# Dummy warm-up matmuls on the Tensor engine ahead of its long waits, with the masks' load awaited before the loop

A Trainium2 kernel in raw Bass, reviewed for correctness before it was run.

## The reference

~~~python
import jax
import jax.numpy as jnp
from jax import lax
import numpy as np
D_MODEL = 1024
BATCH = 1
SEQ = 256
DEPTH = 2
D_FF = 2816
NORM_EPS = 1e-6
N_BRANCH = 3
RW_HEADS = 8
RW_HEAD_DIM = 64
RW_WIDTH = RW_HEADS * RW_HEAD_DIM
RW_DECAY_RANK = 64
RW_ICL_RANK = 64
RW_VRES_RANK = 32
RW_GATE_RANK = 128
RW_GN_EPS = 64e-5
CV_CHANNELS = 512
CONV_TAPS = 31
CV_LN_EPS = 1e-5
MLA_HEADS = 8
MLA_Q_RANK = 384
MLA_KV_RANK = 256
MLA_NOPE = 64
MLA_ROPE = 32
MLA_QK = MLA_NOPE + MLA_ROPE
MLA_V = 64
ROPE_THETA = 10000.0
Q_BLOCK = 128
RW_COLS = 3 * RW_WIDTH + 2 * RW_DECAY_RANK + 2 * RW_ICL_RANK + RW_GATE_RANK
CV_COLS = 2 * CV_CHANNELS
MLA_COLS = MLA_Q_RANK + MLA_KV_RANK + MLA_ROPE
GATE_COLS = N_BRANCH * D_MODEL
N_IN = RW_COLS + CV_COLS + MLA_COLS + GATE_COLS
kernel_name = 'hybrid_rwkv7_conformer_mla_encoder'
def rms_norm(x, g, eps=NORM_EPS):
    xf = x.astype(jnp.float32)
    y = xf * lax.rsqrt(jnp.mean(xf * xf, axis=-1, keepdims=True) + eps)
    return (y * g.astype(jnp.float32)).astype(x.dtype)
def layer_norm(x, g, b, eps):
    xf = x.astype(jnp.float32)
    mu = jnp.mean(xf, axis=-1, keepdims=True)
    xc = xf - mu
    var = jnp.mean(xc * xc, axis=-1, keepdims=True)
    y = xc * lax.rsqrt(var + eps) * g.astype(jnp.float32) + b.astype(jnp.float32)
    return y.astype(x.dtype)
def swiglu(x, w1, w3, w2):
    return (jax.nn.silu(x @ w1) * (x @ w3)) @ w2
def centred_shift_mix(p, mu):
    prev = jnp.pad(p[:, :-1], ((0, 0), (1, 0), (0, 0)))
    nxt = jnp.pad(p[:, 1:], ((0, 0), (0, 1), (0, 0)))
    return p + (0.5 * (prev + nxt) - p) * mu
def rwkv7_bidir_scan(r, w, k, v, a, b):
    def to_time_major(t):
        t = jnp.concatenate([t[:1], jnp.flip(t[1:], axis=2)], axis=0)
        return jnp.moveaxis(t, 2, 0)
    def step(state, inp):
        r_t, w_t, k_t, v_t, a_t, b_t = inp
        sa = jnp.einsum('dbhvk,dbhk->dbhv', state, a_t)
        state = (state * w_t[..., None, :] + sa[..., :, None] * b_t[..., None, :]
                 + v_t[..., :, None] * k_t[..., None, :])
        return state, jnp.einsum('dbhvk,dbhk->dbhv', state, r_t)
    xs = tuple(to_time_major(t) for t in (r, w, k, v, a, b))
    s0 = jnp.zeros(xs[0].shape[1:] + (RW_HEAD_DIM,), jnp.float32)
    _, out = lax.scan(step, s0, xs)
    out = jnp.moveaxis(out, 0, 2)
    return out[0] + jnp.flip(out[1], axis=1)
def rwkv7_branch(p, h, v_first, vres, mu, w0, w_up, a0, a_up, g_up, k_k, k_a, r_k,
                 gn_g, gn_b, w_branch):
    B, S, _ = p.shape
    H, N, C = RW_HEADS, RW_HEAD_DIM, RW_WIDTH
    p = centred_shift_mix(p, mu)
    o1 = 3 * C + 2 * RW_DECAY_RANK
    r, k, v, wd, ad, gd = jnp.split(p, [C, 2 * C, 3 * C, o1, o1 + 2 * RW_ICL_RANK], axis=-1)
    wd = jnp.tanh(wd.reshape(B, S, 2, RW_DECAY_RANK))
    ad = ad.reshape(B, S, 2, RW_ICL_RANK)
    w_log = -jax.nn.softplus(-(w0 + jnp.einsum('bsdr,drc->bsdc', wd, w_up)).astype(jnp.float32)) - 0.5
    decay = jnp.exp(-jnp.exp(w_log))
    icl = jax.nn.sigmoid((a0 + jnp.einsum('bsdr,drc->bsdc', ad, a_up)).astype(jnp.float32))
    g = jax.nn.sigmoid(gd) @ g_up
    if vres is None:
        v_first = v
    else:
        v0, v_down, v_up = vres
        nu = jax.nn.sigmoid(v0 + (h @ v_down) @ v_up)
        v = v + (v_first - v) * nu
    rf, kf, vf = (t.astype(jnp.float32) for t in (r, k, v))
    kk = (kf * k_k).reshape(B, S, H, N)
    kk = kk / jnp.maximum(jnp.linalg.norm(kk, axis=-1, keepdims=True), 1e-12)
    kk = kk.reshape(B, S, 1, C)
    k_dir = kf[:, :, None] * (1.0 + (icl - 1.0) * k_a)
    def heads(t):
        t = jnp.broadcast_to(t, (B, S, 2, C)).reshape(B, S, 2, H, N)
        return jnp.moveaxis(t, 2, 0)
    o = rwkv7_bidir_scan(heads(rf[:, :, None]), heads(decay), heads(k_dir),
                         heads(vf[:, :, None]), heads(-kk), heads(kk * icl))
    o = layer_norm(o, gn_g.reshape(H, N), gn_b.reshape(H, N), RW_GN_EPS)
    k_bonus = jnp.mean(k_dir, axis=2).reshape(B, S, H, N)
    bonus = jnp.sum(rf.reshape(B, S, H, N) * k_bonus * r_k, axis=-1, keepdims=True) * vf.reshape(B, S, H, N)
    o = (o + bonus).reshape(B, S, C).astype(h.dtype)
    return (o * g) @ w_branch, v_first
def conformer_conv_branch(p, dw_w, dw_b, ln_g, ln_b, w_branch):
    val, gate = jnp.split(p, 2, axis=-1)
    u = val * jax.nn.sigmoid(gate)
    half = CONV_TAPS // 2
    u = lax.conv_general_dilated(u, dw_w[:, None, :].astype(u.dtype), window_strides=(1,),
                                 padding=[(half, half)], dimension_numbers=('NWC', 'WIO', 'NWC'),
                                 feature_group_count=CV_CHANNELS) + dw_b
    u = jax.nn.silu(layer_norm(u, ln_g, ln_b, CV_LN_EPS))
    return u @ w_branch
def rope_angles(positions):
    inv = ROPE_THETA ** (-jnp.arange(0, MLA_ROPE, 2, dtype=jnp.float32) / MLA_ROPE)
    ang = positions.astype(jnp.float32)[..., None] * inv
    return jnp.cos(ang)[:, :, None, :], jnp.sin(ang)[:, :, None, :]
def apply_rope_tail(t, cos, sin):
    nope = t[..., :MLA_NOPE]
    rot = t[..., MLA_NOPE:].astype(jnp.float32)
    half = MLA_ROPE // 2
    x1, x2 = rot[..., :half], rot[..., half:]
    rot = jnp.concatenate([x1 * cos - x2 * sin, x2 * cos + x1 * sin], axis=-1)
    return jnp.concatenate([nope, rot.astype(t.dtype)], axis=-1)
def blocked_attention(q, k, v):
    B, S, H, Dq = q.shape
    nb = S // Q_BLOCK
    scale = Dq ** -0.5
    qb = jnp.moveaxis(q.reshape(B, nb, Q_BLOCK, H, Dq), 1, 0)
    def attend(q_blk):
        s = jnp.einsum('bqhd,bkhd->bhqk', q_blk, k).astype(jnp.float32) * scale
        pr = jax.nn.softmax(s, axis=-1).astype(v.dtype)
        return jnp.einsum('bhqk,bkhd->bqhd', pr, v)
    o = lax.map(attend, qb)
    return jnp.moveaxis(o, 0, 1).reshape(B, S, H, v.shape[-1])
def mla_branch(p, cos, sin, q_norm, w_uq, kv_norm, w_ukv, qk_q_g, qk_k_g, w_branch):
    B, S, _ = p.shape
    H = MLA_HEADS
    cq, ckv, k_rope = jnp.split(p, [MLA_Q_RANK, MLA_Q_RANK + MLA_KV_RANK], axis=-1)
    q = (rms_norm(cq, q_norm) @ w_uq).reshape(B, S, H, MLA_QK)
    kv = (rms_norm(ckv, kv_norm) @ w_ukv).reshape(B, S, H, MLA_NOPE + MLA_V)
    k_nope, v = kv[..., :MLA_NOPE], kv[..., MLA_NOPE:]
    k = jnp.concatenate([k_nope, jnp.broadcast_to(k_rope[:, :, None], (B, S, H, MLA_ROPE))], axis=-1)
    q = apply_rope_tail(rms_norm(q, qk_q_g), cos, sin)
    k = apply_rope_tail(rms_norm(k, qk_k_g), cos, sin)
    o = blocked_attention(q, k, v)
    return o.reshape(B, S, H * MLA_V) @ w_branch
def setup_inputs(seed: int = 0) -> dict:
    key = jax.random.key(seed)
    ks = iter(jax.random.split(key, 64))
    L = DEPTH
    def nrm(shape, scale):
        return jax.random.normal(next(ks), shape, jnp.float32) * scale
    def gain(shape):
        return 1.0 + nrm(shape, 0.02)
    D, F = D_MODEL, D_FF
    x = jax.random.normal(next(ks), (BATCH, SEQ, D), jnp.float32)
    positions = (jnp.arange(SEQ, dtype=jnp.int32)[None, :]
                 + jax.random.randint(next(ks), (BATCH, 1), 0, 1024, dtype=jnp.int32))
    return {
        'x': x,
        'positions': positions,
        'norm_ffn1': gain((L, D)),
        'ffn1_w1': nrm((L, D, F), D ** -0.5),
        'ffn1_w3': nrm((L, D, F), D ** -0.5),
        'ffn1_w2': nrm((L, F, D), F ** -0.5),
        'norm_mix': gain((L, D)),
        'w_in': nrm((L, D, N_IN), D ** -0.5),
        'rw_mu': jax.random.uniform(next(ks), (L, RW_COLS), jnp.float32),
        'rw_w0': jax.random.uniform(next(ks), (L, 2, RW_WIDTH), jnp.float32, -4.0, 0.0),
        'rw_w_up': nrm((L, 2, RW_DECAY_RANK, RW_WIDTH), 0.1),
        'rw_a0': nrm((L, 2, RW_WIDTH), 0.1),
        'rw_a_up': nrm((L, 2, RW_ICL_RANK, RW_WIDTH), 0.1),
        'rw_g_up': nrm((L, RW_GATE_RANK, RW_WIDTH), RW_GATE_RANK ** -0.5),
        'rw_k_k': 0.85 + nrm((L, RW_WIDTH), 0.05),
        'rw_k_a': 1.0 + nrm((L, RW_WIDTH), 0.05),
        'rw_r_k': nrm((L, RW_HEADS, RW_HEAD_DIM), 0.1),
        'rw_v0': nrm((L - 1, RW_WIDTH), 0.1),
        'rw_v_down': nrm((L - 1, D, RW_VRES_RANK), D ** -0.5),
        'rw_v_up': nrm((L - 1, RW_VRES_RANK, RW_WIDTH), RW_VRES_RANK ** -0.5),
        'rw_gn_g': gain((L, RW_WIDTH)),
        'rw_gn_b': nrm((L, RW_WIDTH), 0.02),
        'rw_w_branch': nrm((L, RW_WIDTH, D), RW_WIDTH ** -0.5),
        'cv_dw_w': nrm((L, CONV_TAPS, CV_CHANNELS), CONV_TAPS ** -0.5),
        'cv_dw_b': nrm((L, CV_CHANNELS), 0.02),
        'cv_ln_g': gain((L, CV_CHANNELS)),
        'cv_ln_b': nrm((L, CV_CHANNELS), 0.02),
        'cv_w_branch': nrm((L, CV_CHANNELS, D), CV_CHANNELS ** -0.5),
        'mla_q_norm': gain((L, MLA_Q_RANK)),
        'mla_w_uq': nrm((L, MLA_Q_RANK, MLA_HEADS * MLA_QK), MLA_Q_RANK ** -0.5),
        'mla_kv_norm': gain((L, MLA_KV_RANK)),
        'mla_w_ukv': nrm((L, MLA_KV_RANK, MLA_HEADS * (MLA_NOPE + MLA_V)), MLA_KV_RANK ** -0.5),
        'mla_qk_q_g': gain((L, MLA_QK)),
        'mla_qk_k_g': gain((L, MLA_QK)),
        'mla_w_branch': nrm((L, MLA_HEADS * MLA_V, D), (MLA_HEADS * MLA_V) ** -0.5),
        'w_o': nrm((L, D, D), D ** -0.5),
        'norm_ffn2': gain((L, D)),
        'ffn2_w1': nrm((L, D, F), D ** -0.5),
        'ffn2_w3': nrm((L, D, F), D ** -0.5),
        'ffn2_w2': nrm((L, F, D), F ** -0.5),
    }
def reference(x, positions,
              norm_ffn1, ffn1_w1, ffn1_w3, ffn1_w2,
              norm_mix, w_in,
              rw_mu, rw_w0, rw_w_up, rw_a0, rw_a_up, rw_g_up, rw_k_k, rw_k_a, rw_r_k,
              rw_v0, rw_v_down, rw_v_up, rw_gn_g, rw_gn_b, rw_w_branch,
              cv_dw_w, cv_dw_b, cv_ln_g, cv_ln_b, cv_w_branch,
              mla_q_norm, mla_w_uq, mla_kv_norm, mla_w_ukv, mla_qk_q_g, mla_qk_k_g, mla_w_branch,
              w_o,
              norm_ffn2, ffn2_w1, ffn2_w3, ffn2_w2):
    B, S, D = x.shape
    cos, sin = rope_angles(positions)
    splits = [RW_COLS, RW_COLS + CV_COLS, RW_COLS + CV_COLS + MLA_COLS]
    v_first = None
    for i in range(DEPTH):
        x = x + 0.5 * swiglu(rms_norm(x, norm_ffn1[i]), ffn1_w1[i], ffn1_w3[i], ffn1_w2[i])
        h = rms_norm(x, norm_mix[i])
        proj = h @ w_in[i]
        p_rw, p_cv, p_mla, p_gate = jnp.split(proj, splits, axis=-1)
        vres = None if i == 0 else (rw_v0[i - 1], rw_v_down[i - 1], rw_v_up[i - 1])
        y_rw, v_first = rwkv7_branch(p_rw, h, v_first, vres, rw_mu[i], rw_w0[i], rw_w_up[i],
                                     rw_a0[i], rw_a_up[i], rw_g_up[i], rw_k_k[i], rw_k_a[i],
                                     rw_r_k[i], rw_gn_g[i], rw_gn_b[i], rw_w_branch[i])
        y_cv = conformer_conv_branch(p_cv, cv_dw_w[i], cv_dw_b[i], cv_ln_g[i], cv_ln_b[i],
                                     cv_w_branch[i])
        y_mla = mla_branch(p_mla, cos, sin, mla_q_norm[i], mla_w_uq[i], mla_kv_norm[i],
                           mla_w_ukv[i], mla_qk_q_g[i], mla_qk_k_g[i], mla_w_branch[i])
        gates = jax.nn.sigmoid(p_gate).reshape(B, S, N_BRANCH, D)
        merged = gates[:, :, 0] * y_rw + gates[:, :, 1] * y_cv + gates[:, :, 2] * y_mla
        x = x + merged @ w_o[i]
        x = x + 0.5 * swiglu(rms_norm(x, norm_ffn2[i]), ffn2_w1[i], ffn2_w3[i], ffn2_w2[i])
    return x
_drawn_inputs = setup_inputs
def setup_inputs(seed=0):
    import zlib
    import numpy as np
    out = dict(_drawn_inputs(seed))
    spreads = {}
    factors = {'norm_ffn1': 4.245,
     'norm_mix': 3.114,
     'rw_a0': 3.82,
     'rw_k_k': 5.694,
     'rw_k_a': 2.671,
     'rw_v0': 6.962,
     'rw_gn_g': 8.0,
     'rw_gn_b': 6.997,
     'cv_dw_b': 3.376,
     'cv_ln_g': 5.386,
     'cv_ln_b': 6.257,
     'mla_q_norm': 8.0,
     'mla_kv_norm': 8.0,
     'mla_qk_q_g': 8.0,
     'mla_qk_k_g': 8.0,
     'norm_ffn2': 5.391}
    for name, (base, spread) in spreads.items():
        noise = np.random.default_rng([zlib.crc32(name.encode()), seed]).standard_normal(out[name].shape)
        drawn = base * np.exp(spread * noise) if base else spread * noise
        out[name] = jnp.asarray(drawn.astype(out[name].dtype))
    for name, factor in factors.items():
        out[name] = (out[name] * factor).astype(out[name].dtype)
    return out
~~~

## The kernel before

This version passed the check below.

Parts that the change does not touch are left out, as marked.

~~~python
import numpy as np
from contextlib import ExitStack
import concourse.bass as bass
import concourse.mybir as mybir
F = mybir.dt.float32
R = mybir.dt.float32r
BF = mybir.dt.bfloat16
ALU = mybir.AluOpType
ACT = mybir.ActivationFunctionType
AX = mybir.AxisListType
P = 128
D = 1024
S = 256
DEPTH = 2
FF = 2816
KC = D // P
NFF = FF // P
NT = S // P
C = 64
NCH = S // C
H = 8
HD = 64
RW = H * HD
RC = RW // P
CV = 512
TAPS = 31
HALF = TAPS // 2
QR, KVR, ROPE, NOPE = 384, 256, 32, 64
QK = NOPE + ROPE
QC, KVC = QR // P, KVR // P
NORM_EPS, GN_EPS, LN_EPS = 1e-6, 64e-5, 1e-5
DECAY = float(np.exp(-0.5))
SCALE = float(QK) ** -0.5
LEVELS = 6
N_RW, N_VD, N_MLA, N_CV = 15, 1, 6, 8
T_FFN1 = 0
T_MLA = T_FFN1 + 3 * NFF
T_CV = T_MLA + N_MLA
T_RW = T_CV + N_CV
T_VD = T_RW + N_RW
T_BR = T_VD + N_VD
T_WO = T_BR + 3 * (RC + KC)
T_FFN2 = T_WO + KC
T_END = T_FFN2 + 3 * NFF
NORM_BANK = 6
RAW, HL = 3, 3
FFN_BANKS = 6
TILES = -(-T_END // RAW) * RAW
DOWN_ENDS = [((c + 1) * NFF - 1) // KC for c in range(KC)]
ROPE_AT = 2
assert RAW == HL
SUMS = 32
CONV_TAPS = [(t, c) for a in (0, 2) for t in range(TAPS) for c in (a, a + 1)]
BRANCH_ORDER = (2, 1, 0)
RW_COLS, CV_COLS, MLA_COLS = 1920, 1024, 672
VEC = {}
NV = 0
# ... lines 58 to 64 left out
CST = {}
NC = 0
# ... lines 67 to 71 left out
NM = LEV + 2 * (LEVELS - 1) * C
MAGIC = 1.5 * 2.0 ** 23
PI_IN = float(np.nextafter(np.float32(np.pi), np.float32(0)))
# ... lines 75 to 81 left out
TWO_PI = two_pi_parts()
def constants():
# ... lines 84 to 91 left out
    put("ident64", np.tile(np.eye(C), (2, 1)))
# ... lines 93 to 107 left out
    two = lambda m: np.tile(m, (P // C, 1))
# ... lines 109 to 131 left out
    f[:, 0] = np.tile(freq, 2 * P // ROPE)
    put("freq", f)
    put("eps", np.tile(np.array([NORM_EPS, GN_EPS, LN_EPS, 0.0]), (P, 1)))
    return c, masks
PIECES = KC
PAIRS = RC
FILL_A = {"latent squares": 12, "latents normed": 24, "squares": 20, "inverse": 10, "turned": 12, "scored": 20}
for _p in range(PAIRS):
    FILL_A.update({("pair", _p): 8, ("turned pair", _p): 6, ("mixed pair", _p): 9 + _p % 2})
FILL_R = {"key sums": 8, "key inverse": 8, "values": 8}
# ... lines 142 to 178 left out
def program(nc, x, pos, stream, vecs, cst_in, msk_in, lora, wuq_in, wukv_in, out, known):
    ctx = ExitStack()
    with ctx:
        def sb(name, shape, dt=F):
            return ctx.enter_context(nc.sbuf_tensor(name, shape, dt))
        def sem(name):
            return ctx.enter_context(nc.semaphore(name))
        xT = sb("xT", [P, KC, S])
        h = sb("h", [P, KC, 2, S], R)
        with nc.sbuf_tensor("cvx", [P, KC, 2, S], F) as cvx:
# ... lines 189 to 198 left out
        gs = sb("gs", [P, 2, S])
        msk = sb("masks", [P, NM], BF)
        cst = sb("consts", [P, NC])
        vec_t = sb("vec_t", [P, NV])
# ... lines 203 to 207 left out
        ARENA = 26276 + RC * S
        with nc.sbuf_tensor("gg", [P, NFF, 2, S], R) as gg:
            pass
        arena = sb("arena", [P, ARENA])
        banks = ctx.enter_context(nc.psum_tensor("banks", [P, 8, 512], F))
# ... lines 213 to 241 left out
        MB = M0 + 6 * S + RC * (S + TAPS - 1) + Q1
# ... lines 243 to 252 left out
        vm = view(MB + 6 * Q1, NT, RW)
        prob = [view(o, 2, NT, S) for o in (MB + 4 * Q1, ARENA - 2 * Q1)]
        probT = [view(o, 2, NT, S) for o in (MB + 5 * Q1, ARENA - Q1)]
        rn8 = view(MB + 7 * Q1, 2, S)
# ... lines 257 to 276 left out
        MN = G1 + 4 * Q1 + 512
# ... lines 278 to 293 left out
        QUADS = range(2)
# ... lines 295 to 302 left out
        consts_in = sem("consts_in")
        masks_in = sem("masks_in")
        x_in = sem("x_in")
        pos_in = sem("pos_in")
# ... lines 307 to 320 left out
        def layers(eng):
            loop = eng.Fori(0, DEPTH)
            L = loop.__enter__()
# ... lines 324 to 347 left out
        def _(pool):
# ... lines 349 to 366 left out
            first_norm(0)
            pool.dma_start(msk[:, :], msk_in).then_inc(masks_in, 16)
            loop, L = layers(pool)
            pool.wait_ge(*vec.at(("g lo", 0, 2)))
            settled(pool)
            pool.dma_start(pos_i.bitcast(mybir.dt.int32), pos).then_inc(pos_in, 16)
            pool.dma_start(lo_w[:, :, :], lora[L]).then_inc(lora_in, 16)
            pool.dma_start(wuq, wuq_in[L]).then_inc(uk_in, 16)
            pool.dma_start(wukv, wukv_in[L]).then_inc(uk_in, 16)
            norm(1)
            pool.wait_ge(*vec.at(("rstd", 1)))
            settled(pool)
            for c in range(KC):
                nc.gpsimd.tensor_tensor(fsq[:, c, :], xT[:, c, :], rstd[:, 1, :], ALU.mult)\
                    .then_inc(*poo.mark(("x normed", c)))
            pool.wait_ge(*vec.at(("h lo", KC - 1)))
            settled(pool)
            nc.gpsimd.memset(upad[:, :, 0:HALF], 0.0).then_inc(*poo.mark("pad left"))
            nc.gpsimd.memset(upad[:, :, HALF + S:], 0.0).then_inc(*poo.mark("pad right"))
            pool.wait_ge(*act.at("cv mean"))
            settled(pool)
            for c in range(RC):
                nc.gpsimd.tensor_tensor(cvo[:, c, :], cvo[:, c, :], cv_st[:, 0, :], ALU.subtract)\
                    .then_inc(*poo.mark(("cv centred", c)))
            pool.wait_ge(*vec.at("cv inverse"))
            pool.wait_ge(*act.at("cv squares"))
            pool.wait_ge(*poo.at(("cv centred", RC - 1)))
            settled(pool)
            for c in range(RC):
                nc.gpsimd.tensor_tensor(cvo[:, c, :], cvo[:, c, :], cv_st[:, 1, :], ALU.mult)\
                    .then_inc(*poo.mark(("cv normed", c)))
            for c in range(RC):
                pool.wait_ge(*act.at(("cv weighted", c)))
                settled(pool)
                nc.gpsimd.tensor_tensor(cvo[:, c, :], cvo[:, c, :], cv_sq[:, c, :], ALU.mult)\
                    .then_inc(*poo.mark(("cv act", c)))
            for c in range(RC):
                pool.wait_ge(*act.at(("u hi", 1, c)))
                pool.wait_ge(*poo.at(("cv act", c)))
                settled(pool)
                nc.gpsimd.tensor_tensor(c_lo[:, c, :], cvo[:, c, :], c_hi[:, c, :].bitcast(F), ALU.subtract)\
                    .then_inc(*poo.mark(("u", 1, c)))
            norm(2)
            pool.wait_ge(*vec.at(("hx lo", 2, KC - 1)))
            pool.dma_start(vec_t[:, :], vecs[L + 1]).then_inc(vec_in, 16)
            first_norm(L + 1)
            loop.__exit__(None, None, None)
            pool.wait_ge(masks_in, 16)
            pool.wait_ge(pos_in, DEPTH * 16)
            pool.wait_ge(vec_in, (DEPTH + 1) * 16)
            pool.wait_ge(lora_in, DEPTH * 16)
            pool.wait_ge(uk_in, DEPTH * 32)
        @block.tensor
        def _(pe):
            TE = nc.tensor
            def products(o, wh, wl, hi, lo, first, last, **kw):
                TE.matmul(o, wh, hi, start=first, stop=False, **kw)
                TE.matmul(o, wh, lo, start=False, stop=False, **kw)
                return TE.matmul(o, wl, hi, start=False, stop=last, **kw)
            def col_tile(n, slot, o, hi, lo):
                pe.wait_ge(lo_ready, n + 1 + RAW)
                for k in range(KC):
                    last = products(o, whi[:, slot, k * P:(k + 1) * P], wlo[:, slot, k * P:(k + 1) * P],
                                    hi[:, k, :], lo[:, k, :], k == 0, k == KC - 1)
                last.then_inc(tile_used, 1)
            def first_tiles(part, hi, lo, tiles):
                for n, _, _, _ in tiles:
                    pe.wait_ge(lo_ready, n + 1 + RAW)
                for k in range(KC):
                    pe.wait_ge(*part(k))
                    for n, slot, o, clear in tiles:
                        last = products(o, whi[:, slot, k * P:(k + 1) * P], wlo[:, slot, k * P:(k + 1) * P],
                                        hi[:, k, :], lo[:, k, :], k == 0 and clear, k == KC - 1,
                                        skip_group_check=True)
                        if k == KC - 1:
                            last.then_inc(tile_used, 1)
            pe.wait_ge(zeros_set, 2)
            for _ in range(HL):
                TE.matmul(bank[7][:, 0:P], zero_b[0:1, 0:P], zero_b[0:1, 0:P], start=True, stop=True)\
                    .then_inc(tile_used, 1)
            loop, L = layers(pe)
            def norm(i):
                if i == 0:
                    pe.wait_ge(consts_in, 16)
                    pe.wait_ge(first_squares, L * KC + KC)
                    pe.wait_ge(first_sums, L * (KC - 2) + (KC - 2))
                else:
                    pe.wait_ge(*act.at(("squares", i, KC - 1)))
                    pe.wait_ge(*poo.at(("sums", i, KC - 2)))
                for k in (0, KC - 1):
                    m = TE.matmul(bank[NORM_BANK][:, 0:S], cc("ones", P), fsq[:, k, :], start=k == 0, stop=k > 0)
                m.then_inc(*ten.mark(f"norm {i}"))
            def ffn(f, tile0):
                t0 = L * TILES + tile0
                first_tiles((lambda k: (first_lo, L * KC + (k + 1))) if f == 0 else (lambda k: vec.at(("hx lo", 2, k))),
                            hx_hi, hx_lo,
                            [(t0 + e, (tile0 + e) % HL, bank[0][:, e * S:(e + 1) * S], e == 0) for e in range(2)])
                for j in range(1, NFF):
                    if j >= FFN_BANKS:
                        pe.wait_ge(*vec.at(("ab", f, j - FFN_BANKS)))
                    for e in range(2):
                        n = 2 * j + e
                        col_tile(t0 + n, (tile0 + n) % HL, bank[j % FFN_BANKS][:, e * S:(e + 1) * S], hx_hi, hx_lo)
                    if j == 1:
                        norm(2 * f)
                for b in range(KC * NFF):
                    m, j = b // NFF, b % NFF
                    n, w = 2 * NFF + b // KC, slice(b % KC * P, (b % KC + 1) * P)
                    if b % KC == 0:
                        pe.wait_ge(lo_ready, t0 + n + 1 + RAW)
                    if m == 0:
                        pe.wait_ge(*vec.at(("g lo", f, j)))
                    elif j == 0 and m >= 2:
                        pe.wait_ge(*vec.at(("residual", f, m - 2)))
                    o, slot = bank[6 + m % 2], (tile0 + n) % HL
                    TE.matmul(o[:, :], whi[:, slot, w], gg[:, j, :, :], start=j == 0, stop=False, skip_group_check=True)
                    last = TE.matmul(o[:, 0:S], wlo[:, slot, w], gg[:, j, 0, :], start=False, stop=j == NFF - 1,
                                     skip_group_check=True)
                    if b % KC == KC - 1:
                        last.then_inc(tile_used, 1)
                    elif j == NFF - 1:
                        last.then_inc(*ten.mark(("down", f, m)))
            ffn(0, T_FFN1)
            first_tiles(lambda k: vec.at(("hx lo", 1, k)), hx_hi, hx_lo,
                        [(L * TILES + T_MLA + e, (T_MLA + e) % HL, bank[e][:, 0:S], True) for e in range(2)])
            norm(1)
            for i in range(2, N_MLA):
                n = T_MLA + i
                col_tile(L * TILES + n, n % HL, bank[i][:, 0:S], hx_hi, hx_lo)
            def tile_pieces(n, o):
                pe.wait_ge(lo_ready, L * TILES + n + 1 + RAW)
# ... lines 498 to 594 left out
            for j in range(PAIRS):
                TE.matmul(bank[0][0:SUMS, 0:S], cc("es", SUMS, j * SUMS), kn_sq[:, j, :], start=j == 0, stop=False)
            TE.matmul(bank[0][0:SUMS, 0:S], cc("ones", SUMS, 0, ROPE), kr_sq[0:ROPE, :], start=False, stop=True)
            pe.wait_ge(*act.at("q squares"))
            for j in range(PAIRS):
                TE.matmul(bank[0][SUMS:2 * SUMS, 0:S], cc("es", SUMS, j * SUMS), qn_sq[:, j, :], start=j == 0, stop=False)
            for g in range(2):
                m = TE.matmul(bank[0][SUMS:2 * SUMS, 0:S], cc("er", SUMS, g * SUMS), qr_sq[:, g, :],
                              start=False, stop=g == 1)
            m.then_inc(*ten.mark("sums"))
            fa.at("inverse")
            def spread(o, at, n, heads):
                for i, h in enumerate(heads):
                    m = TE.matmul(o[n * i:n * (i + 1), :], ident[at:at + H, at + h:at + h + 1].broadcast_to([H, n]),
                                  rn8[at:at + H, 0, :], start=True, stop=True)
                return m
            pe.wait_ge(*vec.at("inverse"))
            settled(pe)
            for g in range(2):
                m = spread(bank[1][:, g * S:(g + 1) * S], SUMS, ROPE, range(4 * g, 4 * g + 4))
            m.then_inc(*ten.mark("q rotary spread"))
            pe.wait_ge(*vec.at("k rotated"))
            settled(pe)
            for g in range(2):
                m = spread(bank[3][:, g * S:(g + 1) * S], 0, ROPE, range(4 * g, 4 * g + 4))
            m.then_inc(*ten.mark("k rotary spread"))
            pe.wait_ge(*act.at(("q", 1)))
            for j in range(PAIRS):
                m = spread(bank[4 + j // 2][:, (j % 2) * S:(j % 2 + 1) * S], 0, HD, (2 * j, 2 * j + 1))
                if j % 2:
                    m.then_inc(*ten.mark(("k spread", j // 2)))
            pe.wait_ge(*vec.at("q rotary normed"))
            m = TE.matmul(bank[1][:, :], cc("rot", P), qr[:, :, :], start=True, stop=True)
            m.then_inc(*ten.mark("q turned"))
            pe.wait_ge(*act.at(("v", 1)))
            for j in range(PAIRS):
                m = spread(bank[2 - 2 * (j // 2)][:, (j % 2) * S:(j % 2 + 1) * S], SUMS, HD, (2 * j, 2 * j + 1))
                if j % 2:
                    m.then_inc(*ten.mark(("q spread", j // 2)))
            fa.at("turned")
            def scores(p):
                if p:
                    pe.wait_ge(*act.at(("exp", p - 1, 3)))
                for t in range(NT):
                    q = slice(t * P, (t + 1) * P)
                    for e in range(2):
                        r = slice(HD * e, HD * e + HD)
                        TE.matmul(bank[e][:, t * S:(t + 1) * S], qn[r, p, q], kn[r, p, :], start=True, stop=False)
                    for e in range(2):
                        r = slice(ROPE * ((2 * p + e) % 4), ROPE * ((2 * p + e) % 4 + 1))
                        m = TE.matmul(bank[e][:, t * S:(t + 1) * S], qr[r, p // 2, q], kro[r, p // 2, :],
                                      start=False, stop=True)
                m.then_inc(*ten.mark(("scores", p)))
            def turn(p):
                pe.wait_ge(*vec.at(("prob", p)))
                if p:
                    pe.wait_ge(*act.at(("probT", p - 1, 1)))
                for e in range(2):
                    for t in range(NT):
                        for b in range(NT):
                            m = TE.transpose(bank[2 + e][:, b * S + t * P:b * S + (t + 1) * P],
                                             prob[p % 2][:, e, t, b * P:(b + 1) * P], ident)
                    m.then_inc(*ten.mark(("probT", p, e)))
            def mix(p):
                pe.wait_ge(*act.at(("probT", p, 1)))
                if p >= 2:
                    pe.wait_ge(*vec.at(("u", 2, p - 2)))
                for b in range(NT):
                    for e in range(2):
                        m = TE.matmul(bank[4 + p % 2][HD * e:HD * e + HD, 0:S],
                                      vm[:, b, (2 * p + e) * HD:(2 * p + e + 1) * HD],
                                      probT[p % 2][:, e, b, :], start=b == 0, stop=b == NT - 1)
                m.then_inc(*ten.mark(("attended", p)))
            pe.wait_ge(*vec.at(("q normed", 1)))
            scores(0)
            fa.at("scored")
            for p in range(PAIRS):
                if p + 1 < PAIRS:
                    scores(p + 1)
                fa.at(("pair", p))
                turn(p)
                fa.at(("turned pair", p))
                mix(p)
                fa.at(("mixed pair", p))
            pe.wait_ge(*vec.at(("u", 2, RC - 1)))
            fr.at("key sums")
            pe.wait_ge(*act.at("key squares"))
            for j in range(RC):
                m = TE.matmul(bank[4][0:H, 0:S], cc("es", H, j * SUMS), tA[:, j, :], start=j == 0, stop=j == RC - 1)
            m.then_inc(*ten.mark("key sums"))
            fr.at("key inverse")
            pe.wait_ge(*act.at(("column", T_VD)))
            pe.wait_ge(lora_in, L * 16 + 16)
            for c in range(RC):
                m = TE.matmul(bank[c // 2][:, (c % 2) * S:(c % 2 + 1) * S], lo_w[0:32, 3, c * P:(c + 1) * P],
                              wag[0:32, 3, :], start=True, stop=True)
            m.then_inc(*ten.mark("nu"))
            pe.wait_ge(*vec.at("key inverse"))
            for j in range(RC):
                for e in range(2):
                    m = TE.matmul(bank[2 + j // 2][HD * e:HD * e + HD, (j % 2) * S:(j % 2 + 1) * S],
                                  picked(2 * j + e, HD), rn_rw[0:H, 0, :], start=True, stop=True)
            m.then_inc(*ten.mark("key spread"))
            fr.at("values")
            pe.wait_ge(*vec.at("values"))
            pe.wait_ge(*act.at("key rms"))
            for t in range(NT):
                for c in range(RC):
                    m = TE.transpose(bank[4 + t][:, c * P:(c + 1) * P], v_[:, c, t * P:(t + 1) * P], ident)
            m.then_inc(*ten.mark("vt"))
            for d in range(2):
                pe.wait_ge(*act.at("wag"))
                if d == 0:
                    pe.wait_ge(*vec.at("kk"))
                    pe.wait_ge(*act.at("vt"))
                    pe.wait_ge(*act.at("nu"))
                else:
                    pe.wait_ge(*vec.at(("osum", 0)))
                for b0, col in ((0, 0), (2, 1)):
                    for c in range(RC):
                        m = TE.matmul(bank[b0 + c // 2][:, (c % 2) * S:(c % 2 + 1) * S],
                                      lo_w[HD * d:HD * d + HD, col, c * P:(c + 1) * P],
                                      wag[HD * d:HD * d + HD, col, :], start=True, stop=True)
                    m.then_inc(*ten.mark(("lora", d, col)))
                fr.at(("lora", d))
                if d == 0:
                    pe.wait_ge(*vec.at(("conv", *CONV_TAPS[-1][::-1])))
                    for c in range(RC):
                        m = TE.matmul(bank[4][:, 0:S], cc("ones", P), cvo[:, c, :], start=c == 0, stop=c == RC - 1)
                    m.then_inc(*ten.mark("cv mean"))
                fr.at(("kr", d))
                if d == 0:
                    pe.wait_ge(*act.at("cv squares"))
                    for c in range(RC):
                        m = TE.matmul(bank[5][:, 0:S], cc("ones", P), cv_sq[:, c, :], start=c == 0, stop=c == RC - 1)
                    m.then_inc(*ten.mark("cv var"))
                pe.wait_ge(*vec.at(("kr", d)))
                pe.wait_ge(*vec.at(("bt", d)))
                pe.wait_ge(*vec.at(("kt", d)))
                if d == 0:
                    pe.wait_ge(*vec.at("kk"))
                pe.wait_ge(*act.at(("icl", d)))
                pe.wait_ge(*act.at(("sw", d)))
                for i in range(3):
                    for t in range(NT):
                        q = i * NT + t
                        if d == 0 and q == 5:
                            pe.wait_ge(*act.at("cv rms"))
                        for c in range(RC):
                            src = (kr[:, c, t, 0, :], bt[:, c, t * P:(t + 1) * P], kt[:, c, t * P:(t + 1) * P])[i]
                            m = TE.transpose(bank[q][:, c * P:(c + 1) * P], src, ident)
                        m.then_inc(*ten.mark(("tk", d, q)))
                fr.at(("tk", d))
                pe.wait_ge(*act.at(("tk", d, 5)))
                for q in QUADS:
                    if q:
                        pe.wait_ge(*vec.at(("g2", d, 0)))
                    settled(pe)
                    order = [(*m, t, e) for t in range(NT) for i in range(2) for m in members(q)[i::2]
# ... lines 754 to 823 left out
                                    for e in range(2)]
                            for x, h, r, b, e in four:
                                TE.matmul(bank[3 * q + b][r:r + HD, o:o + C], xs[e, x, t, :], g1[e, x, t, 1, :],
                                          start=True, stop=True)
                            for x, h, r, b, e in four:
                                TE.matmul(bank[3 * q + b][r:r + HD, S + o:S + o + C], vt[e, t, h * HD:(h + 1) * HD],
                                          g2[e, x, t, 1, :], start=True, stop=False)
                            for x, h, r, b, e in four:
                                m = TE.matmul(bank[3 * q + b][r:r + HD, S + o:S + o + C], ys[e, x, t, :],
                                              g1[e, x, t, 1, :], start=False, stop=True)
                    m.then_inc(*ten.mark(("o", d, q)))
                fr.at(("o", d))
                for q in QUADS:
                    pe.wait_ge(*vec.at(("o", d, q)))
                    settled(pe)
                    for j in range(2):
                        for t in range(NT):
                            o = (j * NT + t) * P
                            four = [(h, r, tk[HD * e:HD * e + HD, :, t, h * HD:(h + 1) * HD], xs[HD * e:HD * e + HD, x, t, :],
                                     ys[HD * e:HD * e + HD, x, t, :], vt[HD * e:HD * e + HD, t, h * HD:(h + 1) * HD],
                                     bank[3 * q + 2 * e][r:r + HD, o:o + P])
                                    for x, h, r, _ in members(q)[j::2] for e in range(2)]
                            for h, r, tks, x_, y_, v, b in four:
                                TE.matmul(b[:, 0:C], x_, tks[:, 1, :], start=True, stop=True)
                            for h, r, tks, x_, y_, v, b in four:
                                TE.matmul(b[:, C:P], tks[:, 2, :], v, start=True, stop=False)
                            for h, r, tks, x_, y_, v, b in four:
                                m = TE.matmul(b[:, C:P], tks[:, 1, :], y_, start=False, stop=True)
                    m.then_inc(*ten.mark(("pq", d, q)))
                chunks = range(NCH) if d == 0 else range(NCH - 1, -1, -1)
                fr.at(("state", d, 0))
                pe.wait_ge(*vec.at(("qw", d, 1)))
                for i in (1, 2):
                    c, before = chunks[i], chunks[i - 1]
                    if i == 2:
                        fr.at(("state", d, 1))
                        pe.wait_ge(*vec.at(("state", d, 1, 1)))
                    settled(pe)
                    for h in range(H):
                        r, j = HD * (h % 2), h // 2
                        m = TE.matmul(bank[h % 2][r:r + HD, j * HD:(j + 1) * HD], ptr[r:r + HD, j, c, :],
                                      qw[r:r + HD, j, before, :], start=True, stop=True)
                    m.then_inc(*ten.mark(("state", d, i)))
                fr.at(("state", d, 2))
                pe.wait_ge(*vec.at(("state", d, 2, 1)))
                settled(pe)
                for i in (1, 2, 3):
                    c, before = chunks[i], chunks[i - 1]
                    for h in range(H):
                        r, j = HD * (h % 2), h // 2
                        m = TE.matmul(bank[2 + h % 2 + 2 * (j // 2)][r:r + HD, (j % 2) * S + c * C:(j % 2) * S + (c + 1) * C],
                                      qw[r:r + HD, j, before, :], kr[r:r + HD, j, c // 2, 1, (c % 2) * C:(c % 2 + 1) * C],
                                      start=True, stop=True)
                m.then_inc(*ten.mark(("inter", d)))
            pe.wait_ge(*vec.at(("osum", 1)))
            pe.wait_ge(*vec.at("bonus terms"))
            for b in range(2):
                m = TE.matmul(bank[b][:, :], cc("mean64", P), osum[:, 2 * b:2 * b + 2, :], start=True, stop=True)
            m.then_inc(*ten.mark("gn mean"))
            for b in range(2):
                m = TE.matmul(bank[6 + b][:, :], cc("mean64", P), tA[:, 2 * b:2 * b + 2, :], start=True, stop=True)
            m.then_inc(*ten.mark("bonus"))
            for c in range(RC):
                m = TE.matmul(bank[2 + c // 2][:, (c % 2) * S:(c % 2 + 1) * S], lo_w[:, 2, c * P:(c + 1) * P],
                              wag[:, 2, :], start=True, stop=True)
            m.then_inc(*ten.mark("g"))
            pe.wait_ge(*act.at("gn squares"))
            for j in range(RC):
                m = TE.matmul(bank[4][0:H, 0:S], cc("es", H, j * SUMS), tB[:, j, :], start=j == 0, stop=j == RC - 1)
            m.then_inc(*ten.mark("gn sums"))
            pe.wait_ge(*vec.at("gn inverse"))
            for j in range(RC):
                for e in range(2):
                    m = TE.matmul(bank[j // 2][HD * e:HD * e + HD, (j % 2) * S:(j % 2 + 1) * S],
                                  picked(2 * j + e, HD), rn_rw[0:H, 1, :], start=True, stop=True)
            m.then_inc(*ten.mark("gn spread"))
            for _ in branch_pieces(2, 0, 4, 4, u_hi, u_lo):
                pass
            pe.wait_ge(*act.at(("gate", 0, KC - 1)))
            first_tiles(lambda k: vec.at(("m lo", k)), h_hi, h_lo,
                        [(L * TILES + T_WO + e, (T_WO + e) % HL, bank[4 + e][:, 0:S], True) for e in range(2)])
            for c in range(2, KC):
                if c >= 4:
                    pe.wait_ge(*vec.at(("x mixed", c - 4)))
                n = T_WO + c
                col_tile(L * TILES + n, n % HL, bank[4 + c % 4][:, 0:S], h_hi, h_lo)
            ffn(1, T_FFN2)
            for n in range(T_END, TILES):
                pe.wait_ge(lo_ready, L * TILES + n + 1 + RAW)
                TE.matmul(bank[5][:, 0:P], zero_b[0:1, 0:P], zero_b[0:1, 0:P], start=True, stop=True)\
                    .then_inc(tile_used, 1)
            loop.__exit__(None, None, None)
        @block.scalar
        def _(sc):
            SE = nc.scalar
            def hi(L, m):
                sc.wait_ge(raw_in[m % RAW], (L * (TILES // RAW) + (m // RAW + 1)) * 16)
                sc.wait_ge(tile_used, L * TILES + (m + 1))
                SE.copy(whi[:, m % HL, :], raw[:, m % RAW, :]).then_inc(hi_ready, 1)
            sc.wait_ge(x_in, 16)
            sc.wait_ge(vec_in, 16)
            for c in range(KC):
                SE.mul(hx_hi[:, c, :], xT[:, c, :], vv("norm_ffn1", c)).then_inc(first_hi, 1)
            for m in range(HL):
                hi(0, m)
            for c in range(KC):
                SE.activation(fsq[:, c, :], xT[:, c, :], ACT.Square).then_inc(first_squares, 1)
            SE.preload_act_table(ACT.Sigmoid)
            loop, L = layers(sc)
            def used(n):
                sc.wait_ge(tile_used, L * TILES + n + 1 + HL)
            def chunk(i, c):
                if i == 0:
                    sc.wait_ge(vec_in, L * 16 + 32)
                    sc.wait_ge(*vec.at(("residual", 1, c)))
                    SE.mul(hx_hi[:, c, :], xT[:, c, :], vv("norm_ffn1", c)).then_inc(first_hi, 1)
                    SE.activation(fsq[:, c, :], xT[:, c, :], ACT.Square).then_inc(first_squares, 1)
                    return
                sc.wait_ge(*vec.at(("residual", 0, c) if i == 1 else ("x mixed", c)))
                SE.mul(hx_hi[:, c, :], xT[:, c, :], vv("norm_mix" if i == 1 else "norm_ffn2", c))\
                    .then_inc(*act.mark(("hx hi", i, c)))
                SE.activation(fsq[:, c, :], xT[:, c, :], ACT.Square).then_inc(*act.mark(("squares", i, c)))
            def root(i):
                SE.preload_act_table(ACT.Sqrt)
                sc.wait_ge(*ten.at(f"norm {i}"))
                SE.activation(rstd[:, 0, :], bank[NORM_BANK][:, 0:S], ACT.Sqrt, bias=cc("eps", 1, 0), scale=1.0 / D)\
                    .then_inc(*act.mark(("rms", i)))
                SE.preload_act_table(ACT.Sigmoid)
            def ffn(f, tile0):
                def sig(j):
                    sc.wait_ge(*vec.at(("ab", f, j)))
                    SE.activation(g_s[:, j % 2, :], ab[:, j % 3, 0, :], ACT.Sigmoid).then_inc(*act.mark(("sig", f, j)))
                def g_round(j):
# ... lines 957 to 1073 left out
            def exps(p):
# ... lines 1075 to 1078 left out
                for i in range(2 * NT):
                    e, t = i // NT, i % NT
                    SE.activation(prob[p % 2][:, e, t, :], bank[e][:, t * S:(t + 1) * S], ACT.Exp,
                                  bias=mx[:, p % 2, i:i + 1], scale=SCALE, accum_out=mx[:, p % 2, 4 + i:5 + i])\
                        .then_inc(*act.mark(("exp", p, i)))
# ... lines 1084 to 1214 left out
        def _(ve):
            V = nc.vector
            TT, TS, STT = V.tensor_tensor, V.tensor_scalar, V.scalar_tensor_tensor
# ... lines 1218 to 1414 left out
            taps = list(CONV_TAPS)
            def conv(count):
                for t, c in [taps.pop(0) for _ in range(min(count, len(taps)))]:
                    src = upad[:, c, t:t + S]
                    if t == 0:
# ... lines 1420 to 1475 left out
            def pair_max(p):
                ve.wait_ge(*ten.at(("scores", p)))
                if p >= 2:
                    ve.wait_ge(*vec.at(("prob", p - 2)))
                V.reduce_max(mx[:, p % 2, 0:4], banks[:, 0:2, :].rearrange("p e (t k) -> p (e t) k", t=NT), AX.X)\
                    .then_inc(*vec.mark(("rawmax", p)))
                ve.wait_ge(*vec.at(("rawmax", p)))
                TS(mx[:, p % 2, 0:4], mx[:, p % 2, 0:4], -SCALE, None, ALU.mult).then_inc(*vec.mark(("max", p)))
            def pair_probs(p):
                ve.wait_ge(*act.at(("exp", p, 3)))
                V.reciprocal(mx[:, p % 2, 4:8], mx[:, p % 2, 4:8]).then_inc(*vec.mark(("invsum", p)))
                ve.wait_ge(*vec.at(("invsum", p)))
                a = prob[p % 2].rearrange("p e t k -> p (e t) k")
                TT(a, a, mx[:, p % 2, 4:8].unsqueeze(2).broadcast_to([P, 4, S]), ALU.mult).then_inc(*vec.mark(("prob", p)))
            def u_rest(j):
                ve.wait_ge(*act.at(("u hi", 2, j)))
# ... lines 1492 to 1542 left out
            for d in range(2):
# ... lines 1544 to 1585 left out
                fr.at(("tk", d))
                tm = msk[:, d * 2 * C:(d + 1) * 2 * C].unsqueeze(1).unsqueeze(1).broadcast_to([P, 4, NT, 2 * C])
                m1 = msk[:, M1 + d * 2 * C:M1 + (d + 1) * 2 * C].rearrange("p (i n) -> p i n", i=2)
                one = cc("ident64", C)
                for q in QUADS:
                    quad = slice(4 * q, 4 * q + 4)
                    ve.wait_ge(*ten.at(("pairs", d, q)))
                    if d == 0 and q == 0:
                        ve.wait_ge(masks_in, 16)
                    TT(g1[:, quad].rearrange("p x t i n -> p x t (i n)"),
                       banks[:, 0:4, 0:S].rearrange("p x (t n) -> p x t n", t=NT), tm, ALU.mult)\
# ... lines 1597 to 1614 left out
                for lv in range(1, LEVELS):
                    o = LEV + (d * (LEVELS - 1) + lv - 1) * C
                    mask = msk[:, o:o + C].unsqueeze(1).broadcast_to([P, 4 * NT, C])
                    for q in QUADS:
                        ve.wait_ge(*ten.at(("z", d, q, lv)))
# ... lines 1620 to 1743 left out
def laid_out(inputs):
# ... lines 1745 to 1753 left out
    for l in range(DEPTH):
        r = max(l - 1, 0)
        T = stream[l * TILES:(l + 1) * TILES]
# ... lines 1757 to 1771 left out
        T[T_MLA + QC + KVC] = col(np.tile(w_in[:, m0 + QR + KVR:m0 + MLA_COLS], (1, P // ROPE)), 0)
# ... lines 1773 to 1801 left out
        for name, src in (("qk_q", "mla_qk_q_g"), ("qk_k", "mla_qk_k_g")):
            put(name + "_n", np.tile(a[src][l][:NOPE], P // NOPE))
            put(name + "_r", np.tile(a[src][l][NOPE:], P // ROPE))
# ... lines 1805 to 1819 left out
    c, m = constants()
    return {"x": x, "pos": pos, "stream": stream, "vecs": vecs, "cst": c, "msk": m, "lora": lora,
            "wuq": wuq, "wukv": wukv}
def kernel(**inputs):
# ... lines 1824 to 1826 left out
    def build(known):
        nc = bacc.Bacc("TRN2", target_bir_lowering=False, num_devices=1)
        args = [nc.dram_tensor(f"in_{n}", v.shape, mybir.dt.from_np(v.dtype), kind="ExternalInput").ap()
                for n, v in arrays.items()]
        out = nc.dram_tensor("out", (P, KC, S), F, kind="ExternalOutput").ap()
# ... lines 1832 to 1838 left out
~~~

## The change

The Tensor engine's clock drops to half rate after an idle window, so the change fills known waits with throwaway bf16 matmuls that keep the array busy. A helper `warm(count, b)` multiplies the resident mask tile by itself into a PSUM bank that is free at that point. It is called before the softmax transposes, the key sums, the value transposes, the group-norm stages and the output projection. Because `msk` is now read by the Tensor engine, the engine waits once for the masks' DMA before its first instruction.

~~~diff
--- before.py
+++ after.py
@@ -422,8 +422,11 @@
             def products(o, wh, wl, hi, lo, first, last, **kw):
                 TE.matmul(o, wh, hi, start=first, stop=False, **kw)
                 TE.matmul(o, wh, lo, start=False, stop=False, **kw)
                 return TE.matmul(o, wl, hi, start=False, stop=last, **kw)
+            def warm(count, b):
+                for _ in range(count):
+                    TE.matmul(bank[b][:, :], msk[:, 0:P], msk[:, 0:4 * P], start=True, stop=True)
             def col_tile(n, slot, o, hi, lo):
                 pe.wait_ge(lo_ready, n + 1 + RAW)
                 for k in range(KC):
                     last = products(o, whi[:, slot, k * P:(k + 1) * P], wlo[:, slot, k * P:(k + 1) * P],
@@ -439,8 +442,9 @@
                                         hi[:, k, :], lo[:, k, :], k == 0 and clear, k == KC - 1,
                                         skip_group_check=True)
                         if k == KC - 1:
                             last.then_inc(tile_used, 1)
+            pe.wait_ge(masks_in, 16)
             pe.wait_ge(zeros_set, 2)
             for _ in range(HL):
                 TE.matmul(bank[7][:, 0:P], zero_b[0:1, 0:P], zero_b[0:1, 0:P], start=True, stop=True)\
                     .then_inc(tile_used, 1)
@@ -645,11 +649,12 @@
                         m = TE.matmul(bank[e][:, t * S:(t + 1) * S], qr[r, p // 2, q], kro[r, p // 2, :],
                                       start=False, stop=True)
                 m.then_inc(*ten.mark(("scores", p)))
             def turn(p):
-                pe.wait_ge(*vec.at(("prob", p)))
                 if p:
                     pe.wait_ge(*act.at(("probT", p - 1, 1)))
+                warm(6, 2)
+                pe.wait_ge(*vec.at(("prob", p)))
                 for e in range(2):
                     for t in range(NT):
                         for b in range(NT):
                             m = TE.transpose(bank[2 + e][:, b * S + t * P:b * S + (t + 1) * P],
@@ -677,8 +682,9 @@
                 mix(p)
                 fa.at(("mixed pair", p))
             pe.wait_ge(*vec.at(("u", 2, RC - 1)))
             fr.at("key sums")
+            warm(8, 2)
             pe.wait_ge(*act.at("key squares"))
             for j in range(RC):
                 m = TE.matmul(bank[4][0:H, 0:S], cc("es", H, j * SUMS), tA[:, j, :], start=j == 0, stop=j == RC - 1)
             m.then_inc(*ten.mark("key sums"))
@@ -695,8 +701,9 @@
                     m = TE.matmul(bank[2 + j // 2][HD * e:HD * e + HD, (j % 2) * S:(j % 2 + 1) * S],
                                   picked(2 * j + e, HD), rn_rw[0:H, 0, :], start=True, stop=True)
             m.then_inc(*ten.mark("key spread"))
             fr.at("values")
+            warm(24, 5)
             pe.wait_ge(*vec.at("values"))
             pe.wait_ge(*act.at("key rms"))
             for t in range(NT):
                 for c in range(RC):
@@ -874,8 +881,9 @@
                         m = TE.matmul(bank[2 + h % 2 + 2 * (j // 2)][r:r + HD, (j % 2) * S + c * C:(j % 2) * S + (c + 1) * C],
                                       qw[r:r + HD, j, before, :], kr[r:r + HD, j, c // 2, 1, (c % 2) * C:(c % 2 + 1) * C],
                                       start=True, stop=True)
                 m.then_inc(*ten.mark(("inter", d)))
+            warm(12, 0)
             pe.wait_ge(*vec.at(("osum", 1)))
             pe.wait_ge(*vec.at("bonus terms"))
             for b in range(2):
                 m = TE.matmul(bank[b][:, :], cc("mean64", P), osum[:, 2 * b:2 * b + 2, :], start=True, stop=True)
@@ -890,16 +898,18 @@
             pe.wait_ge(*act.at("gn squares"))
             for j in range(RC):
                 m = TE.matmul(bank[4][0:H, 0:S], cc("es", H, j * SUMS), tB[:, j, :], start=j == 0, stop=j == RC - 1)
             m.then_inc(*ten.mark("gn sums"))
+            warm(8, 5)
             pe.wait_ge(*vec.at("gn inverse"))
             for j in range(RC):
                 for e in range(2):
                     m = TE.matmul(bank[j // 2][HD * e:HD * e + HD, (j % 2) * S:(j % 2 + 1) * S],
                                   picked(2 * j + e, HD), rn_rw[0:H, 1, :], start=True, stop=True)
             m.then_inc(*ten.mark("gn spread"))
             for _ in branch_pieces(2, 0, 4, 4, u_hi, u_lo):
                 pass
+            warm(10, 0)
             pe.wait_ge(*act.at(("gate", 0, KC - 1)))
             first_tiles(lambda k: vec.at(("m lo", k)), h_hi, h_lo,
                         [(L * TILES + T_WO + e, (T_WO + e) % HL, bank[4 + e][:, 0:S], True) for e in range(2)])
             for c in range(2, KC):
~~~

## The check

The check is the build for the chip, then a run in the instruction-level simulator with its race detector on. The run must end, and the outputs must be finite and agree with the reference within bounds. The ways it can end:

A. it passes
B. a data race: two accesses to the same memory (SBUF, PSUM or DRAM) that nothing orders, a PSUM bank conflict among them
C. a semaphore race: a wait that different increments can meet, or an increment or clear that is not ordered with a wait and can change what the wait sees
D. deadlock or hang: instructions wait on each other for ever, whether the build finds the cycle, the simulator stops, or the run times out
E. NaN or inf turns up in an output or on the way
F. wrong values: finite, but they differ from the reference by more than the check allows
G. a read of memory that was never written or still holds another tile's data, or an access out of bounds
H. the build refuses the kernel: no space, an operand or instruction that the hardware rules do not allow, or a check of the builder such as low-precision accumulation
I. the chip stops the program with an error

## The review, before the run

The riskiest edit is the new first instruction of the Tensor stream, `pe.wait_ge(masks_in, 16)`. It stands ahead of work on which the other engines' prologues depend.

**Who raises `masks_in`.** Only Pool does, with `pool.dma_start(msk[:, :], msk_in).then_inc(masks_in, 16)`. Pool's stream is in order, and that line comes after `first_norm(0)`.

**What `first_norm(0)` needs.** Its body is left out, but its role is fixed by the Tensor side. `norm(0)` waits for `first_squares` at `L * KC + KC` and for `first_sums` at `L * (KC - 2) + (KC - 2)`, then multiplies only `fsq` chunks 0 and 7. The six `first_sums` are therefore additions over squared chunks, the counterpart of `poo.at(("sums", i, KC - 2))` in the other norms. They cannot run before ScalarE writes `fsq` and raises `first_squares`.

**What ScalarE needs.** Its prologue runs eight `SE.mul`, then `for m in range(HL): hi(0, m)`, and only then the eight `ACT.Square` that raise `first_squares`. `hi(0, 0)` contains `sc.wait_ge(tile_used, L * TILES + (m + 1))`, which asks for `tile_used` ≥ 1. The next two ask for 2 and 3.

**Who raises `tile_used` that early.** Only the three `zero_b` matmuls in the Tensor prologue do, and they now stand below the `masks_in` wait. In the earlier version they waited only for `zeros_set`.

**The circle, with values.**
- Tensor holds at `masks_in` = 0, wanting 16.
- Pool holds in `first_norm(0)` at `first_squares` = 0.
- ScalarE holds in `hi(0, 0)` at `tile_used` = 0, wanting 1.
- Tensor would supply that 1 only after `masks_in`.

Each engine is in order, so none can step past its wait. No DMA already in flight can raise any of the three semaphores. VectorE and the tile stream can only run until they need these engines. The one unseen link is the wait inside `first_norm`; without it, Pool would be summing unwritten `fsq`, and the earlier version would not have passed.

**The warm matmuls themselves.**
- Operands: `msk` is bf16 [128, NM]. NM is at least 2·5·64 = 640, so `msk[:, 0:4 * P]` is in range. The output is 512 fp32, one whole bank. Both operands are bf16. Safe.
- Accumulation: `start=True, stop=True` clears bits over the whole bank, so no open group may share that bank. The visible later users of banks 0, 2 and 5 begin with `start=True`.
- `turn(p)`, bank 2: for p = 0 the spread reader is covered by `("q normed", 1)`. For later p, `("probT", p - 1, 1)` is still awaited before `warm(6, 2)`. Safe.
- `warm(8, 2)`: bank 2's last reader is the last pair's first probT copy, covered by the `("probT", p, 1)` wait in `mix`. Safe.
- `warm(24, 5)`: bank 5 last held an odd pair's attention output, read before `("u", 2, RC - 1)`. Safe on the visible code.
- `warm(12, 0)`: bank 0's state results were read before `("state", 1, 2, 1)`. Safe.
- `warm(8, 5)`: the `inter` results in bank 5 are consumed before `("osum", 1)`. Safe.
- `warm(10, 0)`: bank 0's group-norm spread must be read before `u_hi` and `u_lo` exist, which `branch_pieces` should await. The banks that helper uses are not shown, so this is the least certain of the bank claims.
- Numerics: finite 0/1-style masks, and no result is read. Safe.
- Semaphore counts: `warm` increments nothing, so the mark counts and `tile_used` totals are unchanged. `masks_in` rises once to 16 and is never cleared, so the extra waiter makes no semaphore race.

The place that deserves the least trust is the hoisted `masks_in` wait. It stops the program before any warm matmul runs, so any doubt over bank 0 would come later. The build has nothing to refuse in these instructions.

Chances: A 3%, B 3%, C 1%, D 90%, E 0.5%, F 1%, G 0.5%, H 1%, I 0%.

Forecast: D.

## The result

The version deadlocked.

~~~text
DeadlockException: Deadlock detected!
simulate(): machine quiescent with 9 timeline(s) still parked — deadlock:
  core 0 I-11352: parked on SemWait { wait: SyncWait { sync_type: semaphore, id: 103, ant_name: Some("hi_ready"), wait_mode: sem_ge_imm, wait_value: Some(1), wait_reg: None }, receive_overhead_ns: 7 }
  core 0 I-11354: parked on DeviceAcquire { device: Engine { engine: DVE, component: WAIT_STAGE }, role: OTHER, parts: DeviceParts { mask: 65535, mode: 0 } }
  core 0 I-11356: parked on DeviceAcquire { device: Engine { engine: DVE, component: WAIT_STAGE }, role: OTHER, parts: DeviceParts { mask: 65535, mode: 0 } }
  core 0 I-11358: parked on DeviceAcquire { device: Engine { engine: DVE, component: WAIT_STAGE }, role: OTHER, parts: DeviceParts { mask: 65535, mode: 0 } }
  core 0 I-122: parked on SemWait { wait: SyncWait { sync_type: semaphore, id: 112, ant_name: Some("first_squares"), wait_mode: sem_ge_imm, wait_value: Some(2), wait_reg: None }, receive_overhead_ns: 8 }
  core 0 I-14916: parked on SemWait { wait: SyncWait { sync_type: semaphore, id: 104, ant_name: Some("lo_ready"), wait_mode: sem_ge_reg, wait_value: None, wait_reg: Some("SP_tmp_67") }, receive_overhead_ns: 0 }
  core 0 I-423: parked on SemWait { wait: SyncWait { sync_type: semaphore, id: 107, ant_name: Some("masks_in"), wait_mode: sem_ge_imm, wait_value: Some(16), wait_reg: None }, receive_overhead_ns: 12 }
  core 0 I-8781: parked on SemWait { wait: SyncWait { sync_type: semaphore, id: 105, ant_name: Some("tile_used"), wait_mode: sem_ge_imm, wait_value: Some(1), wait_reg: None }, receive_overhead_ns: 8 }
  core 0 I-8783: parked on DeviceAcquire { device: Engine { engine: Activation, component: WAIT_STAGE }, role: OTHER, parts: DeviceParts { mask: 65535, mode: 0 } }
  Core 0: ACT waits for PE, PE waits for PL, PL waits for ACT.
  The program has branches, so an instruction said to be still to come may never run.
  Core 0: ACT is stuck at I-8781 (TensorCopy, kernel.py:932): tile_used (Sem105) is 0 and must be >= 1. PE I-424 (Matmult, kernel.py:449) would add 1, but comes 1 instruction after I-423, where PE is stuck; 209 more instructions would add to it.
  Core 0: PE is stuck at I-423 (EventSemaphore, just before kernel.py:449): masks_in (Sem107) is 0 and must be >= 16. PL I-144 (DMACopy, kernel.py:368) would add 16, but comes 13 instructions after I-122, where PL is stuck.
[cut]
~~~

## The repair

A later version passed the same check. Against the failing version:

~~~diff
--- before.py
+++ after.py
@@ -418,18 +418,19 @@
             pool.wait_ge(uk_in, DEPTH * 32)
         @block.tensor
         def _(pe):
             TE = nc.tensor
             def products(o, wh, wl, hi, lo, first, last, **kw):
                 TE.matmul(o, wh, hi, start=first, stop=False, **kw)
                 TE.matmul(o, wh, lo, start=False, stop=False, **kw)
                 return TE.matmul(o, wl, hi, start=False, stop=last, **kw)
             def warm(count, b):
+                pe.wait_ge(masks_in, 16)
                 for _ in range(count):
                     TE.matmul(bank[b][:, :], msk[:, 0:P], msk[:, 0:4 * P], start=True, stop=True)
             def col_tile(n, slot, o, hi, lo):
                 pe.wait_ge(lo_ready, n + 1 + RAW)
                 for k in range(KC):
                     last = products(o, whi[:, slot, k * P:(k + 1) * P], wlo[:, slot, k * P:(k + 1) * P],
                                     hi[:, k, :], lo[:, k, :], k == 0, k == KC - 1)
                 last.then_inc(tile_used, 1)
             def first_tiles(part, hi, lo, tiles):
@@ -437,19 +438,18 @@
                     pe.wait_ge(lo_ready, n + 1 + RAW)
                 for k in range(KC):
                     pe.wait_ge(*part(k))
                     for n, slot, o, clear in tiles:
                         last = products(o, whi[:, slot, k * P:(k + 1) * P], wlo[:, slot, k * P:(k + 1) * P],
                                         hi[:, k, :], lo[:, k, :], k == 0 and clear, k == KC - 1,
                                         skip_group_check=True)
                         if k == KC - 1:
                             last.then_inc(tile_used, 1)
-            pe.wait_ge(masks_in, 16)
             pe.wait_ge(zeros_set, 2)
             for _ in range(HL):
                 TE.matmul(bank[7][:, 0:P], zero_b[0:1, 0:P], zero_b[0:1, 0:P], start=True, stop=True)\
                     .then_inc(tile_used, 1)
             loop, L = layers(pe)
             def norm(i):
                 if i == 0:
                     pe.wait_ge(consts_in, 16)
                     pe.wait_ge(first_squares, L * KC + KC)
~~~

## Which parts matter

Each of these was run through the same check:

- only the part of the repair at lines 427 to 427 (from `for _ in range(count):`) of the failing version: deadlocked, as before
- only the part of the repair at lines 446 to 446 (from `pe.wait_ge(masks_in, 16)`) of the failing version: passed the check

## Why

The fault is one line placed too early. The change puts `pe.wait_ge(masks_in, 16)` at the head of the Tensor stream, above `pe.wait_ge(zeros_set, 2)` and the `HL` = 3 `zero_b` matmuls that each do `.then_inc(tile_used, 1)`.

Code order on the three engines closes a circle:
- **Tensor.** The waiter is I-423, on `masks_in`. The first increment of `tile_used`, I-424, comes one instruction later.
- **ScalarE.** The prologue runs eight `SE.mul`, then `hi(0, m)` three times, then the eight `ACT.Square` that raise `first_squares`. For L = 0 and m = 0, `sc.wait_ge(tile_used, L * TILES + (m + 1))` asks for 1. It is parked there as I-8781, so no square is written.
- **Pool.** `first_norm(0)` comes before `pool.dma_start(msk[:, :], msk_in).then_inc(masks_in, 16)`. I-122 waits for `first_squares` to reach 2. The masks' DMA, I-144, comes 13 instructions later.

So Tensor waits for Pool's DMA, Pool waits for ScalarE's squares, and ScalarE waits for Tensor's `tile_used`. The tool prints the same circle: "ACT waits for PE, PE waits for PL, PL waits for ACT." Its caveat about branches does not weaken this. Pool's and ScalarE's parked waits are in the code above their `layers` loops, and so is Tensor's.

The other parked entries fit the circle. I-11352 waits for `hi_ready` ≥ 1, which in the printed lines only `hi` raises. I-14916 waits for `lo_ready`, which the Tensor stream also awaits. The `WAIT_STAGE` entries are instructions held behind a parked one on DVE and on Activation.

The version before the change had no such circle. Its Tensor prologue waited only for `zeros_set`, so `tile_used` reached 3, ScalarE got through `hi` to the squares, and Pool got through `first_norm(0)` to the DMA.

The part of the repair that cures the fault is the removal of line 446. Run alone, it passed the check. It breaks the circle itself: the three `tile_used` increments no longer depend on Pool's masks DMA.

The new `pe.wait_ge(masks_in, 16)` inside `warm` does not cure the deadlock. With it alone the program deadlocked as before, since the head wait was still there. Its purpose is to order the masks' DMA before the Tensor reads of `msk`, and it stands where it can be met. The first call is in `turn(0)`, inside the loop, after the prologue increments. `masks_in` is raised once and never cleared, so every later call finds 16.

The check did not ask for that wait, as the run with the removal alone shows. Among the lines printed, no Tensor wait follows from the masks' completion before `turn(0)`. VectorE's `ve.wait_ge(masks_in, 16)` stands at the first `("pairs", 0, 0)` step, which comes later. Whether a left-out line gives that order, or the race detector accepted the read for another reason, the evidence does not settle. Keeping the wait is the sounder form.

The `warm` calls, their counts, their banks and the moved `vec.at(("prob", p))` wait in `turn` have no part in the fault. They are unchanged in the version that passed.

## On a chip

A chip would very likely hang too, though this was not run: each engine runs its own stream in order and the three waits can never be met, a cause that the Trainium skill's "Debugging Trainium Hangs" page lists as an unsatisfiable set of semaphore waits. This rests on the code's order and that page.

## The review in hindsight

The review forecast D and named the circle that the tool then printed. The deciding step was to read ScalarE's prologue in order: "`hi(0, 0)` contains `sc.wait_ge(tile_used, L * TILES + (m + 1))`, which asks for `tile_used` ≥ 1", with the squares only after it. That showed that the zero matmuls are not mere setup but something ScalarE, and then Pool, depends on.

The body of `first_norm` was left out. The review inferred its wait from `norm(0)` on the Tensor side and from the fact that the earlier version passed. The tool confirmed it: I-122 waits on `first_squares`, for 2.

The bank claims were not tested by the failing run. The repaired version keeps every `warm` call with its count and bank, and it passed, which agrees with them, the doubtful `warm(10, 0)` included.

One point went unexamined: which later place could carry the masks' wait, and whether anything else orders the DMA before the Tensor reads. It did not affect the forecast.

## What to carry to other kernels

When a wait is added at the head of an engine's stream, list every increment below it and find who waits for each. Then follow the awaited semaphore back to its producer, through all that precedes the increment in the producer's in-order stream. If the producer must first pass a wait that only increments below the new wait can meet, even through other engines, the program deadlocks. Put a wait for an operand's load just before that operand's first use, and check that the increments that other engines need in order to start stand above it.
